# A change to a kernel

A Trainium2 kernel in Tile. Each change is traced through the code before it is run; then its result is given, and at the end why.

## The inputs

From the reference program:

~~~python
D_MODEL = 2048
BATCH = 1
SEQ = 256
DEPTH = 2
D_FF = 4 * D_MODEL
NORM_EPS = 1e-6
MLA_HEADS = 8
MLA_Q_RANK = 512
MLA_KV_RANK = 512
MLA_NOPE_DIM = 128
MLA_ROPE_DIM = 64
MLA_V_DIM = 128
ROPE_THETA = 10000.0
Q_BLOCK = 128
MOBA_HEADS = 8
MOBA_HEAD_DIM = 128
MOBA_BLOCK = 256
MOBA_TOPK = 3
MOBA_Q_CHUNK = 16
DIL_WINDOWS = (128, 512, 2048)
DIL_RATES = (1, 4, 16)
N_DIL = 3
DIL_HEADS_PER_GROUP = 4
DIL_HEAD_DIM = 128
SWA_Q_HEADS = 16
SWA_KV_HEADS = 2
SWA_HEAD_DIM = 64
SWA_WINDOW = 128
BAND = 128
EVEN_IN = MLA_Q_RANK + MLA_KV_RANK + MLA_ROPE_DIM + 3 * MOBA_HEADS * MOBA_HEAD_DIM
EVEN_OUT = MLA_HEADS * MLA_V_DIM + MOBA_HEADS * MOBA_HEAD_DIM
ODD_IN = 3 * N_DIL * DIL_HEADS_PER_GROUP * DIL_HEAD_DIM + (SWA_Q_HEADS + 2 * SWA_KV_HEADS) * SWA_HEAD_DIM
ODD_OUT = DIL_HEADS_PER_GROUP * DIL_HEAD_DIM + SWA_Q_HEADS * SWA_HEAD_DIM
kernel_name = "hybrid_mla_moba_dilated_swa_trunk"
_drawn_inputs = setup_inputs
def setup_inputs(seed: int = 0) -> dict:
    key = jax.random.key(seed)
    ks = jax.random.split(key, 15)
    n_even = (DEPTH + 1) // 2
    n_odd = DEPTH // 2
    f32 = jnp.float32
    def w(k, shape, fan_in):
        return jax.random.normal(k, shape, f32) * fan_in ** -0.5
    def gain(k, shape):
        return 1.0 + 0.05 * jax.random.normal(k, shape, f32)
    return {
        "x": jax.random.normal(ks[0], (BATCH, SEQ, D_MODEL), f32),
        "attn_norm": gain(ks[1], (DEPTH, D_MODEL)),
        "mlp_norm": gain(ks[2], (DEPTH, D_MODEL)),
        "w_up": w(ks[3], (DEPTH, D_MODEL, D_FF), D_MODEL),
        "w_down": w(ks[4], (DEPTH, D_FF, D_MODEL), D_FF),
        "ev_w_in": w(ks[5], (n_even, D_MODEL, EVEN_IN), D_MODEL),
        "ev_q_norm": gain(ks[6], (n_even, MLA_Q_RANK)),
        "ev_w_uq": w(ks[7], (n_even, MLA_Q_RANK, MLA_HEADS * (MLA_NOPE_DIM + MLA_ROPE_DIM)), MLA_Q_RANK),
        "ev_kv_norm": gain(ks[8], (n_even, MLA_KV_RANK)),
        "ev_w_ukv": w(ks[9], (n_even, MLA_KV_RANK, MLA_HEADS * (MLA_NOPE_DIM + MLA_V_DIM)), MLA_KV_RANK),
        "ev_w_out": w(ks[10], (n_even, EVEN_OUT, D_MODEL), EVEN_OUT),
        "od_w_in": w(ks[11], (n_odd, D_MODEL, ODD_IN), D_MODEL),
        "od_sinks": 0.5 * jax.random.normal(ks[12], (n_odd, SWA_Q_HEADS), f32),
        "od_w_out": w(ks[13], (n_odd, ODD_OUT, D_MODEL), ODD_OUT),
        "final_norm": gain(ks[14], (D_MODEL,)),
    }
def setup_inputs(seed=0):
    import zlib
    import numpy as np
    out = dict(_drawn_inputs(seed))
    spreads = {}
    factors = {'ev_q_norm': 8.0, 'ev_kv_norm': 5.621, 'od_sinks': 10.608}
    for name, (base, spread) in spreads.items():
        noise = np.random.default_rng([zlib.crc32(name.encode()), seed]).standard_normal(out[name].shape)
        drawn = base * np.exp(spread * noise) if base else spread * noise
        out[name] = __import__('jax').numpy.asarray(drawn.astype(out[name].dtype))
    for name, factor in factors.items():
        out[name] = (out[name] * factor).astype(out[name].dtype)
    return out
~~~

## The kernel

This version passes the check below. Parts that the changes do not touch are left out, as marked.

~~~python
import math
from contextlib import ExitStack
import numpy as np
import concourse.bass as bass
import concourse.tile as tile
from concourse import mybir
from concourse._compat import with_exitstack
F32 = mybir.dt.float32
F32R = mybir.dt.float32r
BF16 = mybir.dt.bfloat16
AF = mybir.ActivationFunctionType
OP = mybir.AluOpType
X = mybir.AxisListType.X
P = 128
T = 256
D = 2048
KT = D // P
# ... lines 18 to 20 left out
RAW_BUFS, HI_BUFS, LO_BUFS = 3, 5, 4
def slopes(n):
    return [float(2.0 ** (-8.0 * (i + 1) / n)) for i in range(n)]
class Jobs:
    def __init__(self, budget):
        self.t, self.budget = 0, budget
        self.jobs, self.done, self.owner = [], set(), {}
    def spawn(self, gen, keys=(), delay=0, pe=0.0):
        job = [gen, self.t + delay, pe, False, None]
        self.jobs.append(job)
        for k in keys:
            self.owner[k] = job
    def step(self, job):
        job[3] = True
        try:
            delay, pe, *ready = next(job[0])
            job[1], job[2], job[4] = self.t + delay, pe, ready[0] if ready else None
        except StopIteration:
            self.jobs.remove(job)
        job[3] = False
    def need(self, key):
        rounds = 0
        while key not in self.done:
            last = self.owner[key]
            for job in list(self.jobs):
                if job in self.jobs and not job[3]:
                    self.step(job)
                if key in self.done or job is last and rounds < 8:
                    break
            rounds += 1
    def tick(self):
        used = 0.0
        for job in list(self.jobs):
            while job in self.jobs and job[1] <= self.t:
                if job[4] and not job[4]():
                    break
                if job[2] and used and used + job[2] > self.budget:
                    break
                used += job[2]
                self.step(job)
        self.t += 1
    def drain(self):
        while self.jobs:
            self.step(self.jobs[0])
class Ring:
    def __init__(self, jobs, bufs):
        self.jobs, self.bufs, self.keys = jobs, bufs, []
    def full(self):
        return len(self.keys) >= self.bufs and self.keys[-self.bufs] not in self.jobs.done
    def take(self, key):
        if self.full():
            self.jobs.need(self.keys[-self.bufs])
        self.keys.append(key)
class Unit:
    def __init__(self, load):
        self.load, self.users, self.raw = load, 0, None
class Chunk:
    def __init__(self, unit, kts, views, prep=None, prods=()):
        self.unit, self.kts, self.views, self.prep, self.prods = unit, kts, views, prep, prods
        unit.users += 1
class Block:
    def __init__(self, kind, chunks, mov, done, tiles=2, take=None, extra=None):
        self.extra = extra
        self.kind, self.chunks, self.mov, self.done, self.tiles = kind, chunks, mov, done, tiles
        self.total = len(chunks) if kind == "S" else sum(len(c.kts) for c in chunks)
        self.take = take
        self.count, self.ps = 0, None
@with_exitstack
def trunk(ctx, tc, x, attn_norm, mlp_norm, w_up, w_down, ev_w_in, ev_q_norm, ev_w_uq, ev_kv_norm,
          ev_w_ukv, ev_w_out, od_w_in, od_sinks, od_w_out, final_norm, c_perm, c_rope, c_dist, out):
    nc = tc.nc
# ... lines 92 to 98 stand in the diff
    need = jobs.need
    act = nc.scalar.activation
    tt = nc.vector.tensor_tensor
    stt = nc.vector.scalar_tensor_tensor
    mm = nc.tensor.matmul
# ... lines 104 to 110 stand in the diff
        act(dst[:, :, 0:T], src, AF.Copy, scale=scale)
        tt(dst[:, :, T:], src, f32(dst[:, :, 0:T]), op=OP.subtract)
    xr = x.rearrange("b (t p) d -> p (b t) d", p=P)
    xin, early = [], []
    NG = 72
    gT = res.tile([P, NG], F32, name="gT")
    g_both = tmp.tile([P, 2, P], F32, name="t", bufs=3)
    g_first, g_rest = g_both[0:16, 0], g_both[0:56, 1]
    rows = "l (k p) -> (l k) p"
    nc.scalar.dma_start(g_first, attn_norm[0:1].rearrange(rows, p=P))
# ... lines 121 to 123 left out
    ident, perm = misc[:, 0], misc[:, 1]
    warm = tmp.tile([P, 512], BF16, name="t", bufs=3)
    nc.vector.memset(warm, 0.0)
    ones = res.tile([P, 2], F32, name="ones")
    nc.vector.memset(ones, 1.0)
    nc.vector.tensor_scalar(ident, jp, 0.0, None, op0=OP.is_equal)
    nc.gpsimd.dma_start(g_rest[0:16], attn_norm[1:2].rearrange(rows, p=P))
    nc.gpsimd.dma_start(g_rest[16:48], mlp_norm.rearrange(rows, p=P))
    nc.gpsimd.dma_start(g_rest[48:52], ev_q_norm.rearrange(rows, p=P))
    nc.gpsimd.dma_start(g_rest[52:56], ev_kv_norm.rearrange(rows, p=P))
# ... lines 134 to 141 stand in the diff
        if "warm" not in st:
            st["warm"] = banks()[:, 0]
        ps = st["warm"]
        for _ in range(n):
            mm(ps, warm[:, 0:P], warm, start=True, stop=True)
    def load_x(b):
        nc.sync.dma_start(xin[b], xr[:, :, b * T:(b + 1) * T])
    def gains(src, n, c):
        ps = side()
        nc.tensor.transpose(ps[:, 0:n], src, ident[0:n, 0:n])
# ... lines 152 to 155 left out
    xs_all = res.tile([P, KT, 2 * T], F32R, name="xs")
    def new_phase():
        st["acc"] = res.tile([P, 2, T], F32, name="acc", bufs=1)
        st["n"] = st.get("n", 0) + 1
    def make_xs(b, g0):
        xs = xs_all[:, 2 * b:2 * b + 2]
        for j in range(2):
            g = gT[:, g0 + 2 * b + j:g0 + 2 * b + j + 1]
            act(xs[:, j, 0:T], xT[b][:, j], AF.Copy, scale=g)
            stt(xs[:, j, T:], xT[b][:, j], g, f32(xs[:, j, 0:T]), op0=OP.mult, op1=OP.subtract)
        jobs.done.add(("xs", st["n"], b))
        squares(b)
    def squares(b):
        acc = st["acc"]
        if b == 0:
            act(acc, xT[b], AF.Square)
        else:
            t = temp()
            act(t, xT[b], AF.Square)
            tt(acc, acc, t, op=OP.add)
            if b == 7:
                tt(acc[:, 0], acc[:, 0], acc[:, 1], op=OP.add)
    def sum_squares(acc, ms, size):
        ps = side()
        for tok in range(2):
            mm(ps[:, tok:tok + 1], acc[:, 0, tok * P:(tok + 1) * P], ones[:, 0:1], start=True, stop=True)
        nc.vector.tensor_scalar(ms, ps[:, 0:2], 1.0 / size, EPS, op0=OP.mult, op1=OP.add)
    def broadcast(r, rB):
        ps = side()
        for tok in range(2):
            nc.tensor.transpose(ps[:, tok * P:(tok + 1) * P], r[:, tok:tok + 1].to_broadcast([P, P]), ident)
        act(rB, ps[:, 0:T], AF.Copy)
    def norm_job(n, power, fill_ms=None):
        acc = st["acc"]
# ... lines 190 to 199 left out
        st["r"] = r
        yield 1, 1
        rB = res.tile([P, T], F32, name="rB", bufs=2)
        broadcast(r, rB)
        st["rB"] = rB
        jobs.done.add(("rB", n))
    def start_norm(power, fill_ms=None):
        n = st["n"]
        jobs.spawn(norm_job(n, power, fill_ms), keys=[("rB", n)], delay=2, pe=1)
# ... lines 209 to 216 left out
        jobs.spawn(x_job(b, g0, power), keys=[("xs", st["n"], b)])
        jobs.step(jobs.owner[("xs", st["n"], b)])
    def xs_of(n):
        def mov(kt):
            need(("xs", n, kt // 2))
            return xs_all[:, kt]
        return mov
    def w_chunks(w, c0, groups, width=512):
        view = w.rearrange("(k p) c -> p k c", p=P)
        parts = [[] for _ in range(width // T)]
        for ks in groups:
            n = len(ks)
            def load(raw, a=ks[0], n=n):
                nc.sync.dma_start(raw[:, 0:n * width].rearrange("p (k c) -> p k c", c=width),
                                  view[:, a:a + n, c0:c0 + width])
            unit = Unit(load)
            for i, part in enumerate(parts):
                def views(raw, dst, n=n, i=i):
                    return [(dst[:, 0:n * T].rearrange("p (k c) -> p k c", c=T),
                             raw[:, 0:n * width].rearrange("p (k c) -> p k c", c=width)[:, :, i * T:(i + 1) * T])]
                part.append(Chunk(unit, ks, views))
        return parts
    def fours(n):
        return [list(range(k, k + 4)) for k in range(0, n, 4)]
# ... lines 241 to 243 left out
    def evac(ps, dst, scale=None, rB=None):
# ... lines 245 to 253 left out
    def scores(pairs, dist, cs, u):
        for h in range(2):
            ps = side()
            n = len(pairs[h])
            for i, (q, k) in enumerate(pairs[h]):
                mm(ps[:, 0:P], q[:, 0:P], k[:, 0:P], start=(i == 0), stop=(i == n - 1))
            for i, (q, k) in enumerate(pairs[h]):
                mm(ps[:, P:3 * P], q[:, P:T], k, start=(i == 0), stop=(i == n - 1))
            stt(u[:, h], dist, cs[h], ps[:, 0:3 * P], op0=OP.mult, op1=OP.add)
# ... lines 263 to 269 left out
    def normalise(u, rl):
        for h in range(2):
            nc.vector.tensor_scalar(u[:, h, 0:P], u[:, h, 0:P], rl[:, 0, h:h + 1], None, op0=OP.mult)
            nc.vector.tensor_scalar(u[:, h, P:], u[:, h, P:], rl[:, 1, h:h + 1], None, op0=OP.mult)
    def transpose_p(u):
        for h in range(2):
            ps = side()
            for i in range(3):
                nc.tensor.transpose(ps[:, i * P:(i + 1) * P], u[:, h, i * P:(i + 1) * P], ident)
            act(u[:, h], ps[:, 0:3 * P], AF.Copy)
    def att_job(pool, ring, pairs, dist, cs, v, dst, key, sink=None, wait=None):
        while ring.full():
            yield 1, 2, lambda: not ring.full()
        ring.take(key)
# ... lines 284 to 289 left out
        if sink is not None:
            nsk = sink.unsqueeze(1).to_broadcast([P, 2, 2])
            tt(nm, nm, nsk, op=OP.min)
            e = pool.tile([P, 2, 2], F32, name="e", bufs=4)
            tt(e, nm, nsk, op=OP.subtract)
# ... lines 295 to 299 left out
        if sink is not None:
            tt(l, l, e, op=OP.add)
# ... lines 302 to 312 left out
        if late:
            yield 1, 1
        dst = dst()
        ps = side()
        n = dst.shape[1]
        for h in range(2):
            o = ps[:, (h % n) * T:(h % n + 1) * T]
            mm(o, v[0](h, 0), u[:, h, 0:T], start=(n == 2 or h == 0), stop=False)
            mm(o[:, P:T], v[0](h, 1), u[:, h, T:3 * P], start=False, stop=(n == 2 or h == 1))
        split_into(dst, ps[:, 0:n * T].rearrange("p (n t) -> p n t", t=T))
# ... lines 323 to 329 stand in the diff
    def consume(block, i, hi, lo):
        if block.kind == "S":
            return consume_products(block, i, hi, lo)
        if block.ps is None:
            block.ps = (block.take or banks)()
        ps, tiles, kts = block.ps, block.tiles, block.chunks[i].kts
        hi = hi[:, 0:len(kts) * tiles * P].rearrange("p (k c) -> p k c", c=tiles * P)
        lo = lo[:, 0:len(kts) * tiles * P].rearrange("p (k c) -> p k c", c=tiles * P)
        if block.kind == "N":
            order = [(n, tok) for n in range(len(kts)) for tok in range(2)]
        elif block.kind == "last" and block.count + len(kts) == block.total:
            order = [(n, j) for j in range(tiles) for n in range(len(kts))]
        else:
            order = [(n, j) for n in range(len(kts)) for j in range(tiles)]
        if block.extra and block.count + len(kts) == block.total:
            block.extra(ps)
        for n, j in order:
            m = block.mov(kts[n])
            first, last = block.count + n == 0, block.count + n == block.total - 1
            if block.kind == "N":
                o = ps[:, j, 0:T]
                xh, xl = m[:, j * P:(j + 1) * P], m[:, T + j * P:T + (j + 1) * P]
                mm(o, xh, hi[:, n], start=first, stop=False)
                mm(o, xh, lo[:, n], start=False, stop=False)
                mm(o, xl, hi[:, n], start=False, stop=last)
# ... lines 355 to 363 stand in the diff
                mm(ps[j], lo[:, n, c], m[:, 0:T], start=False, stop=last)
            else:
                if not last:
                    mm(ps[:, j], hi[:, n, c], m, start=first, stop=False)
                mm(ps[:, j, 0:T], lo[:, n, c], m[:, 0:T], start=False, stop=False)
                if last:
                    mm(ps[:, j], hi[:, n, c], m, start=False, stop=True)
        block.count += len(kts)
        if block.count == block.total:
            block.done(ps)
    def consume_products(block, i, hi, lo):
# ... lines 375 to 394 stand in the diff
        if block.count == block.total:
            block.done("s1", block.ps["s1"])
    def even_mixer():
        g_attn, g_mlp = 0, 32
        pool_ctx = ExitStack()
        E = {}
        phase = {}
        def open_pool():
            open_banks(pool_ctx, "even_ps")
            pool = E["pool"] = pool_ctx.enter_context(tc.tile_pool(name="even", bufs=1, reuse_waits="tile"))
            early.extend(pool.tile([P, 512], F32, name="mla", bufs=rings["mla"].bufs) for _ in range(2))
# ... lines 406 to 418 left out
        def qkv(key, name="qkv"):
            rings[name].take(key)
            return E["pool"].tile([P, 2, T], F32, name=name, bufs=rings[name].bufs)
        n0 = 1
        mov = xs_of(n0)
        def lat_done(name, b, g0):
            def done(ps):
                lat = E[name, b] = qkv(name)
                evac(ps, lat)
                if b == 1:
                    jobs.spawn(lat_job(name, g0), keys=[name], delay=2)
            return done
        def lat_job(name, g0):
            pool = E["pool"]
            while not jobs.done >= ({("rB", n0)} if name == "latq" else {("rB", n0), "latq sums"}):
                yield 1, 0
            acc = E["pool"].tile([P, 2, T], F32, name="lacc", bufs=1)
            for b in range(2):
                lat = E[name, b]
                tt(lat, lat, st["rB"][:, None, :].to_broadcast([P, 2, T]), op=OP.mult)
                if b == 0:
                    act(acc, lat, AF.Square)
                else:
                    t = temp()
                    act(t, lat, AF.Square)
                    tt(acc, acc, t, op=OP.add)
                    tt(acc[:, 0], acc[:, 0], acc[:, 1], op=OP.add)
# ... lines 446 to 449 left out
            jobs.done.add(name + " sums")
# ... lines 451 to 453 left out
            rB = tmp.tile([P, T], F32, name="lrB", bufs=1)
            broadcast(r, rB)
            for b in range(2):
                lat = E[name, b]
                for j in range(2):
                    stt(lat[:, j], lat[:, j], gT[:, g0 + 2 * b + j:g0 + 2 * b + j + 1], rB,
                        op0=OP.mult, op1=OP.mult)
# ... lines 461 to 469 left out
        first = [[0], [1], [2, 3], [4, 5], [6, 7]] + fours(KT)[2:]
# ... lines 471 to 476 left out
        def kpe_views(a):
            def views(raw, dst):
                dv = dst.rearrange("p (k d c) -> p k d c", d=2, c=64)
                rv = raw[:, a * 64:(a + 8) * 64].rearrange("p (k c) -> p k c", c=64)
                return [(dv[:, :, d], rv) for d in range(2)]
# ... lines 482 to 493 left out
        def kpe_done(ps):
# ... lines 495 to 500 left out
            def job():
                rotate(kp, 1, [(slice(0, 64), E["kA"][0:64].unsqueeze(1)),
                               (slice(64, 128), E["kB"][64:128].unsqueeze(1))])
                jobs.done.add("kpe")
                yield 1, 0
            jobs.spawn(job(), keys=["kpe"], delay=2, pe=1)
        unit = Unit(kpe_load)
        add(Block("T", [Chunk(unit, list(range(a, a + 8)), kpe_views(a)) for a in (0, 8)], mov, kpe_done, tiles=1))
# ... lines 509 to 511 left out
        def dst(i):
# ... lines 513 to 517 left out
        def moba(pr):
            S = {"v": []}
# ... lines 520 to 523 left out
            def dk(ps):
                q, k = S["q"], qkv(("scores", key))
                evac(ps, k, rB=st["rB"])
                jobs.spawn(att_job(E["pool"], rings["u"], [[(q[:, h], k[:, h])] for h in range(2)], E["dist"][:, 0],
                                   [-sl8[2 * pr + h] for h in range(2)], S["v"], lambda: dst(4 + pr), key, wait="mla done" if pr >= 2 else None),
                           keys=[key, ("scores", key)], delay=2, pe=2)
# ... lines 530 to 538 left out
        def cut(view, pr, width, a, b):
            def views(raw, dst):
                rv = raw[:, 0:8 * width].rearrange("p (k h c) -> p k h c", h=2, c=width)
                return [(dst[:, 0:8 * (b - a)].rearrange("p (k h c) -> p k h c", h=2, c=b - a), rv[:, :, :, a:b])]
            return views
        def mla(pr):
            S = {"v": []}
# ... lines 546 to 551 left out
            def d_rope(ps):
# ... lines 553 to 556 left out
                def job():
                    rotate(qp, 1, [(slice(0, P), qp)])
                    jobs.done.add(("qp", pr))
                    yield 1, 0
# ... lines 561 to 564 left out
            def dk(ps):
                q, k = S["q"], qkv(("scores", key), "mla")
                evac(ps, k)
                def job():
                    def ready():
                        return jobs.done >= {"kpe", ("qp", pr)}
                    while not ready():
                        yield 1, 2, ready
                    qp = S["qp"][:, 0]
                    yield from att_job(E["pool"], rings["u"], [[(q[:, 0], k[:, 0]), (qp, E["kA"])],
                                                               [(q[:, 1], k[:, 1]), (qp, E["kB"])]], E["dist"][:, 1],
                                       [-1.0, -1.0], S["v"], lambda: dst(pr), key)
                    if pr == 3:
                        jobs.done.add("mla done")
# ... lines 579 to 584 left out
            return [Block("T", [Chunk(u_q, kl, cut(uq, pr, 192, 128, 192))], lat_mov("latq"), d_rope, tiles=1),
                    Block("T", [Chunk(u_q, kl, cut(uq, pr, 192, 0, 128))], lat_mov("latq"), dq),
                    Block("T", [Chunk(u_kv, kl, cut(ukv, pr, 256, 0, 128))], lat_mov("latkv"), dk),
                    Block("N", [Chunk(u_kv, kl, cut(ukv, pr, 256, 128, 256))], lat_mov("latkv"), dv)]
        for half in range(2):
# ... lines 590 to 610 left out
    def odd_mixer():
        g_mlp = 48
        n0 = 3
        pool_ctx = ExitStack()
        E = {}
        mov = xs_of(n0)
        ring_u = Ring(jobs, 2)
        def open_pool():
            open_banks(pool_ctx, "odd_ps")
            pool = E["pool"] = pool_ctx.enter_context(tc.tile_pool(name="odd", bufs=1, reuse_waits="tile"))
# ... lines 621 to 634 left out
        def kv_done(ps):
# ... lines 636 to 638 left out
            def job():
                nc.vector.tensor_copy(E["kA"][0:64], kv[0:64, 0])
                nc.vector.tensor_copy(E["kB"][64:128], kv[64:128, 0])
                s = side()
                for tok in range(2):
                    nc.tensor.transpose(s[:, tok * P:(tok + 1) * P], kv[:, 1, tok * P:(tok + 1) * P], ident)
                sv = s[:, 0:T].rearrange("p (t c) -> p t c", c=P)
                act(E["vA"][:, :, 0:64], sv[:, :, 0:64], AF.Copy)
                act(E["vB"][:, :, 64:128], sv[:, :, 64:128], AF.Copy)
                jobs.done.add("skv")
                yield 1, 0
# ... lines 650 to 652 left out
        def swa(ii):
            view = od_w_in.rearrange("(k p) c -> p k c", p=P)
            chunks = [[], []]
            for ks in fours(KT):
# ... lines 657 to 661 left out
                unit = Unit(load)
                for h in range(2):
                    def views(raw, dst, h=h):
                        rv = raw.rearrange("p (k v h g c) -> p k v h g c", k=4, v=2, h=2, g=2)
                        dv = dst.rearrange("p (k g v c) -> p k g v c", k=4, g=2, v=2)
                        return [(dv[:, :, g], rv[:, :, :, h, g]) for g in range(2)]
                    chunks[h].append(Chunk(unit, ks, views))
            def done(h):
                def f(ps):
# ... lines 671 to 674 left out
                    for hh in range(2):
# ... lines 676 to 678 left out
                        jobs.spawn(att_job(E["pool"], ring_u, [[(q[:, hh], E["kA"])], [(q[:, hh], E["kB"])]],
# ... lines 680 to 682 left out
                                   keys=[("od", j)], delay=2, pe=2)
# ... lines 684 to 689 left out
        def dil(sp):
            S = {}
# ... lines 692 to 737 left out
            def dv(g):
                def done(ps):
                    v = S["v", g] = tile_("qd", [P, 2, T], 6)
                    for tok in range(2):
                        act(v[:, tok], ps[:, tok, 0:T], AF.Copy, scale=st["r"][:, tok:tok + 1])
                    if g == 2:
                        jobs.spawn(pv_job(), keys=[("oc", sp)], delay=1, pe=2)
                return done
            def pv_job():
                need(("dp", sp))
                ps = side()
                o = ps.rearrange("p (h t) -> p h t", t=T)
                for h in range(2):
                    for g in range(3):
                        v, u = S["v", g], S["u", g]
                        mm(o[:, h], v[:, 0, h * P:(h + 1) * P], u[:, h, 0:T], start=(g == 0), stop=False)
                        mm(o[:, h, P:T], v[:, 1, h * P:(h + 1) * P], u[:, h, T:3 * P], start=False, stop=(g == 2))
# ... lines 755 to 760 left out
        for g, i in [(g, i) for g in range(3) for i in range(2)] + [(g, 2) for g in range(3)]:
            c = w_chunks(od_w_in, 1536 * i + 512 * g, fours(KT))
            pair(Block(A[i][0], c[0], mov, A[i][1](g)), Block(B[i][0], c[1], mov, B[i][1](g)))
        def o_chunks(c0):
            parts = w_chunks(od_w_out, c0, [list(range(4))])
            extra = [[], []]
            for a in (0, 4):
                def load(raw, a=a):
                    rv = raw.rearrange("p (k c) -> p k c", c=512)
# ... lines 770 to 773 left out
                unit = Unit(load)
                for i in range(2):
                    extra[i].append(Chunk(unit, [4 + a + k for k in range(4)], parts[i][0].views))
            return [e + p for e, p in zip(extra, parts)]
# ... lines 778 to 780 left out
                return oC[kt // 2][:, kt % 2]
            need(("od", kt - 4))
            return oD[kt - 4][:, 0]
        out_proj(o_chunks, o_mov, g_mlp)
        return open_pool, pool_ctx.close
    def mlp(layer, last):
        n0 = 2 + 2 * layer
        mov = xs_of(n0)
        g_next = 16
        pool_ctx = ExitStack()
# ... lines 791 to 796 stand in the diff
            for i in range(2):
                c = slice(i * D // 2, (i + 1) * D // 2)
# ... lines 799 to 817 stand in the diff
                    h = E["pool"].tile([P, 7, 2 * P], F32R, name="hs", bufs=2 * nb)
# ... lines 819 to 824 stand in the diff
                        tt(r[:, 5], r[:, 4], r[:, 1], op=OP.subtract)
                        tt(r[:, 7], r[:, 3], r[:, 5], op=OP.subtract)
                        act(h[:, :, 0:P], r[:, 1:8], AF.Copy)
                        tt(h[:, :, P:], r[:, 1:8], f32(h[:, :, 0:P]), op=OP.subtract)
                    hs[grp, b] = h
                    jobs.done.add(("h", layer, grp, b))
                    yield 1, 0
                jobs.spawn(job(), keys=[("h", layer, grp, b)], delay=1)
            return f
        def product_chunks(wd, c0):
            view = wd.rearrange("(k p) c -> p k c", p=P)
            chunks = []
            for a in range(0, W // P, 4):
                def load(raw, a=a):
                    nc.sync.dma_start(raw.rearrange("p (k c) -> p k c", c=512), view[:, a:a + 4, c0:c0 + 512])
                unit = Unit(load)
# ... lines 841 to 888 stand in the diff
            g = hs["sum", cb] = E["pool"].tile([P, 2, 2, T], F32, name="sum", bufs=2)
            for tok, half, src in ((0, 0, p4), (0, 1, p7), (1, 0, p2), (1, 1, p3)):
                nc.gpsimd.dma_start(g[:, tok, half], src)
            jobs.done.add(("sum", cb))
        def add_sums(b):
            def f(ps):
                need(("sum", b // 2))
                g = hs["sum", b // 2]
                for j in range(2):
                    o = ps[j] if isinstance(ps, list) else ps[:, j]
                    for tok in range(2):
                        mm(o[:, tok * P:(tok + 1) * P], g[:, tok, b % 2, j * P:(j + 1) * P], ident,
                           start=False, stop=False)
            return f
        def down_done(b):
            def f(ps):
# ... lines 905 to 911 stand in the diff
                else:
                    x_done(b, g_next, 2)
            return f
        def eights(w, c0, n):
            view = w.rearrange("(k p) c -> p k c", p=P)
            chunks = []
            for a in range(0, n, 8):
                def load(raw, a=a):
                    nc.sync.dma_start(raw.rearrange("p (k c) -> p k c", c=T), view[:, a:a + 8, c0:c0 + T])
                unit = Unit(load)
                for h in range(2):
                    def views(raw, dst, h=h):
                        return [(dst, raw[:, h * 1024:(h + 1) * 1024])]
# ... lines 925 to 933 stand in the diff
                return hs[grp, pr]
            blocks = [Block("S", product_chunks(down[grp * W:(grp + 1) * W], cb * 512), mov, products_done(grp, cb))
                      for cb in range(4)]
            return [(block, i) for block in blocks for i in range(len(block.chunks))]
        stream.extend(up_list(0))
        for grp in range(NGRP - 1):
            s, u = product_list(grp), up_list(grp + 1)
            for i in range(len(u)):
                stream.extend(s[2 * i:2 * i + 2] + u[i:i + 1])
        def h_mov(kt):
            need(("h", layer, NGRP - 1, kt // 2))
            return hs[NGRP - 1, kt // 2][:, kt % 2]
        wd = down[FF - W:]
        for b in range(8):
            if last and b == 7:
                add(Block("last", eights(wd, b * T, W // P), h_mov, lambda ps: last_block(E, ps), take=take_last,
                          extra=add_sums(b)))
            else:
                add(Block("U", eights(wd, b * T, W // P), h_mov, down_done(b), take=take_up, extra=add_sums(b)))
        return open_pool, pool_ctx.close
    def final_block(E, b):
        if b == 0:
            new_phase()
            st["o"] = res.tile([P, 2, D], F32, name="xs")
        def job():
            yield 2, 1
            squares(b)
            if b == 6:
                acc = st["acc"]
                tt(acc[:, 0], acc[:, 0], acc[:, 1], op=OP.add)
            ps = side()
            pv = ps.rearrange("p (t c) -> p t c", c=T)
            for tok in range(2):
                for j in range(2):
                    nc.tensor.transpose(pv[:, tok, j * P:(j + 1) * P], xT[b][:, j, tok * P:(tok + 1) * P], ident)
            fn = E["fn"](b * T, T)
            tt(st["o"][:, :, b * T:(b + 1) * T], pv, fn[:, None, :].to_broadcast([P, 2, T]), op=OP.mult)
        jobs.spawn(job())
        jobs.step(jobs.jobs[-1])
    def last_block(E, ps):
        jobs.drain()
        o, acc, xl = st["o"], st["acc"], xT[7]
        t, sq = temp(), temp()
        for j in range(2):
# ... lines 978 to 984 stand in the diff
        def turn_out(j):
            for tok in range(2):
                nc.tensor.transpose(turn[:, j * T + tok * P:j * T + (tok + 1) * P], xl[:, j, tok * P:(tok + 1) * P], ident)
            c0 = 7 * T + j * P
            tt(o[:, :, c0:c0 + P], turn[:, j * T:(j + 1) * T].rearrange("p (t c) -> p t c", c=P),
               E["fn"](c0, P)[:, None].to_broadcast([P, 2, P]), op=OP.mult)
        add_up(acc[:, 0], True, False)
        turn_out(0)
        add_up(sq[:, 0], False, False)
        add_up(sq[:, 1], False, True)
        ms = tmp.tile([P, 2], F32, name="ms", bufs=2)
        nc.vector.tensor_scalar(ms, sums[:, :, 0], 1.0 / D, EPS, op0=OP.mult, op1=OP.add)
# ... lines 997 to 1000 left out
        W = D // 4
        for q in range(4):
            c = slice(q * W, (q + 1) * W)
            nc.vector.tensor_scalar(o[:, 0, c], o[:, 0, c], r[:, 0:1], None, op0=OP.mult)
            act(o[:, 1, c], o[:, 1, c], AF.Copy, scale=r[:, 1:2])
# ... lines 1006 to 1008 left out
    for f in (even_mixer, lambda: mlp(0, False), odd_mixer, lambda: mlp(1, True)):
        a = len(stream)
        phases.append((a,) + tuple(f()))
    starts = {p[0]: i for i, p in enumerate(phases)}
    total = len(stream)
    his, los = {}, {}
    units = []
    for block, c in stream:
        if block.chunks[c].unit not in units[-2:]:
            units.append(block.chunks[c].unit)
    at = {"load": 0, "free": 0, "hi": 0, "lo": 0}
    def load_to(n):
        while at["load"] < min(n, len(units)):
            unit = units[at["load"]]
            n = at["load"]
            unit.raw = early[n] if n < len(early) else wts.tile([P, 2048], F32, name="raw", bufs=RAW_BUFS)
            unit.load(unit.raw)
            at["load"] += 1
    def views(i, dst):
        block, c = stream[i]
        chunk = block.chunks[c]
        return chunk.views(chunk.unit.raw, dst)
    def hi_to(n):
        while at["hi"] < min(n, total):
            i = at["hi"]
            his[i] = wts.tile([P, 1024], F32R, name="hi", bufs=HI_BUFS)
            prep = stream[i][0].chunks[stream[i][1]].prep
            if prep:
                prep()
            for d, r in views(i, his[i]):
                act(d, r, AF.Copy)
            at["hi"] += 1
    def lo_to(n):
        while at["lo"] < min(n, total):
            i = at["lo"]
            los[i] = wts.tile([P, 1024], F32R, name="lo", bufs=LO_BUFS)
            for (d, r), (h, _) in zip(views(i, los[i]), views(i, his[i])):
                tt(d, r, f32(h), op=OP.subtract)
            at["lo"] += 1
            unit = stream[i][0].chunks[stream[i][1]].unit
            unit.users -= 1
            if unit.users == 0:
                at["free"] += 1
                load_to(max(at["free"], len(early)) + RAW_BUFS)
# ... lines 1053 to 1055 left out
    def chunk(i):
        block, c = stream[i]
# ... lines 1058 to 1072 left out
        act(h, x_k, AF.Copy, scale=g)
# ... lines 1074 to 1115 left out
    for i in range(START):
        chunk(i)
        blocks = beside.get(i, [])
# ... lines 1119 to 1127 left out
    jobs.spawn(x_sums(), keys=["sums"], delay=3)
# ... lines 1129 to 1135 left out
        block, c = stream[i]
# ... lines 1137 to 1143 left out
def _constants():
    perm = np.eye(P, dtype=np.float32)[np.arange(P) ^ 32]
    half = 32
# ... lines 1147 to 1157 left out
def kernel(**inputs):
# ... lines 1159 to 1163 left out
    for name in _INS + list(consts):
# ... lines 1165 to 1168 left out
        args.append(nc.dram_tensor(name, a.shape, mybir.dt.from_np(a.dtype), kind="ExternalInput").ap())
# ... lines 1170 to 1174 left out
~~~

## The check

Each version is built for the chip and then run in the instruction-level simulator with its race detector on. The run must end, and the outputs must be finite and agree with the reference within bounds. A version can fail by a data race, a semaphore race, a deadlock, NaN or inf, wrong values, a read of memory that it has not written, or a refusal by the build. The simulator fills memory that was never written with NaN and refuses most reads of bytes that still belong to an earlier tile. Tile gives a tile its slot at its first write; tiles of one tag take their slots in the order in which the code first writes them, while other ready work may be reordered; a deadlock over slots is found when the kernel is built.

## Change 1, to the kernel above

~~~diff
--- before.py
+++ after.py
@@ -92,7 +92,6 @@
     wts = ctx.enter_context(tc.tile_pool(name="wts", bufs=1))
     res = ctx.enter_context(tc.tile_pool(name="res", bufs=1))
     tmp = ctx.enter_context(tc.tile_pool(name="tmp", bufs=1))
-    psum = ctx.enter_context(tc.tile_pool(name="psum", bufs=1, space=bass.MemoryType.PSUM))
     dram = ctx.enter_context(tc.tile_pool(name="dram", bufs=1, space=bass.MemoryType.DRAM))
     ctx.enter_context(tc.manual_schedule())
     jobs = Jobs(2)
@@ -104,7 +103,7 @@
     def f32(ap):
         return ap.bitcast(F32)
     def side():
-        return psum.tile([P, 512], F32, name="side", bufs=2)
+        return st["side"]()
     def temp():
         return tmp.tile([P, 2, T], F32, name="t", bufs=3)
     def split_into(dst, src, scale=1.0):
@@ -134,8 +133,9 @@
     nc.gpsimd.dma_start(perm, c_perm)
     st = {}
     def open_banks(pool_ctx, name):
-        st["banks"] = pool_ctx.enter_context(
+        pool = st["banks"] = pool_ctx.enter_context(
             tc.tile_pool(name=name, bufs=1, space=bass.MemoryType.PSUM, reuse_waits="tile"))
+        st["side"] = lambda: pool.tile([P, 512], F32, name="side", bufs=2)
     def banks(name="mm", bufs=3):
         return st["banks"].tile([P, 2, 512], F32, name=name, bufs=bufs)
     def keep_warm(n):
@@ -323,7 +323,7 @@
         jobs.done.add(key)
     stream = []
     X11, X22, X12, S1, S2, S3, S4 = range(7)
-    HOME = {1: ("s0", 0), 2: ("s0", 1), 3: ("s0", 2), 5: ("s1", 0), 7: ("s1", 1), 6: ("s1", 2), 4: ("s1", 3)}
+    HOME = {1: ("s0", 0), 2: ("s0", 1), 3: ("s0", 2), 8: ("s0", 3), 5: ("s1", 0), 7: ("s1", 1), 6: ("s1", 2), 4: ("s1", 3)}
     def add(block):
         for i in range(len(block.chunks)):
             stream.append((block, i))
@@ -355,9 +355,10 @@
                 continue
             c = slice(j * P, (j + 1) * P)
             if block.kind == "U":
-                mm(ps[:, j], hi[:, n, c], m[:, 0:T], start=first and j == 0, stop=False)
-                mm(ps[:, j], hi[:, n, c], m[:, T:], start=False, stop=False)
-                mm(ps[:, j], lo[:, n, c], m[:, 0:T], start=False, stop=last and j == 1)
+                o = ps[:, j, 0:T]
+                mm(o, hi[:, n, c], m[:, 0:T], start=first, stop=False)
+                mm(o, hi[:, n, c], m[:, T:], start=False, stop=False)
+                mm(o, lo[:, n, c], m[:, 0:T], start=False, stop=last)
             elif block.kind == "last":
                 mm(ps[j], hi[:, n, c], m[:, 0:T], start=first, stop=False)
                 mm(ps[j], hi[:, n, c], m[:, T:], start=False, stop=False)
@@ -375,20 +376,17 @@
         chunk = block.chunks[i]
         if block.ps is None:
             block.ps = {}
-        n = len(chunk.prods)
-        hi = hi[:, 0:n * 2 * T].rearrange("p (o q c) -> p o q c", q=2, c=T)
-        lo = lo[:, 0:n * 2 * T].rearrange("p (o q c) -> p o q c", q=2, c=T)
-        for o, (a, prod) in enumerate(chunk.prods):
+        for o, (m, a, pr, prod) in enumerate(chunk.prods):
             half, at = HOME[prod]
             if half not in block.ps:
                 block.ps[half] = banks(half, 1)
             ps = block.ps[half].rearrange("p b c -> p (b c)")[:, at * T:(at + 1) * T]
-            for q, pr in enumerate(chunk.kts):
-                x = block.mov(pr)
-                first, last = block.count < 4 and q == 0, block.count >= block.total - 4 and q == 1
-                mm(ps, x[:, a, 0:P], hi[:, o, q], start=first and at % 2 == 0, stop=False)
-                mm(ps, x[:, a, 0:P], lo[:, o, q], start=False, stop=False)
-                mm(ps, x[:, a, P:], hi[:, o, q], start=False, stop=last and (at % 2 == 1 or prod == 3))
+            bank = [(c, n) for c, ch in enumerate(block.chunks) for n, pd in enumerate(ch.prods)
+                    if HOME[pd[3]][0] == half and HOME[pd[3]][1] // 2 == at // 2]
+            x, w = block.mov(pr), slice(m * T, (m + 1) * T)
+            mm(ps, x[:, a, 0:P], hi[:, w], start=(i, o) == bank[0], stop=False)
+            mm(ps, x[:, a, 0:P], lo[:, w], start=False, stop=False)
+            mm(ps, x[:, a, P:], hi[:, w], start=False, stop=(i, o) == bank[-1])
         block.count += 1
         if block.count == block.total - 2:
             block.done("s0", block.ps["s0"])
@@ -791,6 +789,11 @@
         E = {}
         def open_pool():
             open_banks(pool_ctx, f"mlp{layer}_ps")
+            turn = [0]
+            def free_half():
+                turn[0] ^= 1
+                return banks(f"s{turn[0]}", 1)[:, 0]
+            st["side"] = free_half
             E["pool"] = pool_ctx.enter_context(tc.tile_pool(name=f"mlp{layer}", bufs=1, reuse_waits="tile"))
         def load_gain():
             fn = [E["pool"].tile([P, D // 2], F32, name=n) for n in ("w13", "w24")]
@@ -799,19 +802,23 @@
                 nc.gpsimd.dma_start(fn[i], final_norm[c].unsqueeze(0).to_broadcast([P, D // 2]))
             E["fn"] = lambda c0, n: fn[c0 // (D // 2)][:, c0 % (D // 2):c0 % (D // 2) + n]
         NGRP = 8
+        PLAIN = (3,)
         W = FF // NGRP
         nb = W // T
         up, down = w_up[layer], w_down[layer]
-        sums = [dram.tile([P, 7 * T], F32, name=f"sums{layer}_{cb}") for cb in range(4)]
+        sums = [dram.tile([P, 8 * T], F32, name=f"sums{layer}_{cb}") for cb in range(4)]
         hs = {}
         def take_up():
-            return st["banks"].tile([P, 2, T], F32, name="up", bufs=2)
+            return banks("up", 2)
         def take_last():
-            return [banks(f"s{j}", 1)[:, 0, 0:T] for j in range(2)]
+            ps = banks("up", 2)
+            return [ps[:, j, 0:T] for j in range(2)]
         def up_done(grp, b):
             def f(ps):
                 t = temp()
-                act(t, ps, AF.Relu)
+                act(t, ps[:, :, T:], AF.Copy)
+                tt(t, ps[:, :, 0:T], t, op=OP.add)
+                act(t, t, AF.Relu)
                 r = E["pool"].tile([P, 8, P], F32, name="hr", bufs=1)
                 act(r[:, 0:4].rearrange("p (j k) t -> p j (k t)", j=2), t, AF.Square)
                 def job():
@@ -819,6 +826,9 @@
                     if grp == NGRP - 1:
                         h = h.rearrange("p o t -> p (o t)")[:, 0:4 * T].rearrange("p (j t) -> p j t", j=2)
                         split_into(h, r[:, 0:4].rearrange("p (j k) t -> p j (k t)", j=2))
+                    elif b in PLAIN:
+                        act(h[:, 0:4, 0:P], r[:, 0:4], AF.Copy)
+                        tt(h[:, 0:4, P:], r[:, 0:4], f32(h[:, 0:4, 0:P]), op=OP.subtract)
                     else:
                         tt(r[:, 4], r[:, 0], r[:, 2], op=OP.add)
                         tt(r[:, 6], r[:, 1], r[:, 0], op=OP.subtract)
@@ -841,48 +851,75 @@
                 made = {}
                 def blocks(raw):
                     return raw.rearrange("p (q k h c) -> p q k h c", q=2, k=2, c=T)
-                def four(t):
-                    return t.rearrange("p (o q c) -> p o q c", o=2, q=2)
-                def prep13(unit=unit, made=made):
+                def prep13(unit=unit, made=made, nq=sum(a // 2 + q not in PLAIN for q in range(2))):
                     w = blocks(unit.raw)
-                    t = made[13] = E["pool"].tile([P, 1024], F32, name="w13")
-                    tt(four(t), w[:, :, :, 1].rearrange("p q k c -> p k q c"),
-                       w[:, :, 0].rearrange("p q h c -> p h q c"), op=OP.subtract)
-                def prep24(unit=unit, made=made):
+                    t = made[13] = E["pool"].tile([P, 1024], F32, name="w13")[:, 0:2 * nq * T]
+                    tt(t.rearrange("p (o q c) -> p o q c", o=2, q=nq), w[:, 0:nq, :, 1].rearrange("p q k c -> p k q c"),
+                       w[:, 0:nq, 0].rearrange("p q h c -> p h q c"), op=OP.subtract)
+                def prep24(unit=unit, made=made, nq=sum(a // 2 + q not in PLAIN for q in range(2))):
                     w = blocks(unit.raw)
-                    t = made[24] = E["pool"].tile([P, 1024], F32, name="w24")
-                    tt(four(t)[:, 0], four(made[13])[:, 1], w[:, :, 0, 0], op=OP.add)
-                    tt(four(t)[:, 1], w[:, :, 1, 0], four(t)[:, 0], op=OP.subtract)
-                def plain(raw, dst):
-                    return [(four(dst), blocks(raw)[:, :, :, 0].rearrange("p q k c -> p k q c"))]
-                def single(raw, dst):
-                    return [(dst[:, 0:512].rearrange("p (q c) -> p q c", q=2), blocks(raw)[:, :, 1, 1])]
-                def of(name, made=made):
-                    return lambda raw, dst: [(dst, made[name])]
-                ks = [a // 2, a // 2 + 1]
-                chunks += [Chunk(unit, ks, plain, prods=((X11, 1), (X12, 2))),
-                           Chunk(unit, ks, single, prods=((S4, 3),)),
-                           Chunk(unit, ks, of(13), prep13, ((S1, 5), (S3, 7))),
-                           Chunk(unit, ks, of(24), prep24, ((S2, 6), (X22, 4)))]
+                    t = made[24] = E["pool"].tile([P, 1024], F32, name="w24")[:, 0:2 * nq * T]
+                    t2, t4 = (t.rearrange("p (o q c) -> p o q c", o=2, q=nq)[:, i] for i in range(2))
+                    t3 = made[13].rearrange("p (o q c) -> p o q c", o=2, q=nq)[:, 1]
+                    tt(t2, t3, w[:, 0:nq, 0, 0], op=OP.add)
+                    tt(t4, w[:, 0:nq, 1, 0], t2, op=OP.subtract)
+                def views_of(*parts, made=made):
+                    def views(raw, dst):
+                        at, out = 0, []
+                        for n, src in parts:
+                            out.append((dst[:, at * T:(at + n) * T].rearrange("p (o c) -> p o c", c=T), src(blocks(raw))))
+                            at += n
+                        return out
+                    return views
+                def column(w):
+                    return w[:, :, :, 0].rearrange("p q k c -> p (q k) c")
+                prs = [a // 2, a // 2 + 1]
+                prod = [q for q in range(2) if prs[q] not in PLAIN]
+                plain = [q for q in range(2) if prs[q] in PLAIN]
+                nq = len(prod)
+                one, two, three, four_ = [], [], [], []
+                for q in range(2):
+                    if q in prod:
+                        one += [(2 * q, X11, prs[q], 1), (2 * q + 1, X12, prs[q], 2)]
+                    else:
+                        one += [(2 * q, 1, prs[q], 2), (2 * q + 1, 3, prs[q], 2),
+                                (2 * q, 0, prs[q], 4), (2 * q + 1, 2, prs[q], 4)]
+                rest = [(nq, lambda w, nq=nq: w[:, 0:nq, 1, 1])] if nq else []
+                two += [(i, S4, prs[q], 3) for i, q in enumerate(prod)]
+                for i, q in enumerate(plain):
+                    m = nq + 2 * i
+                    rest.append((2, lambda w, q=q: w[:, q, :, 1]))
+                    two += [(m, 1, prs[q], 3), (m + 1, 3, prs[q], 3), (m, 0, prs[q], 8), (m + 1, 2, prs[q], 8)]
+                chunks += [Chunk(unit, prs, views_of((4, column)), prods=one),
+                           Chunk(unit, prs, views_of(*rest), prods=two)]
+                if nq:
+                    def made_views(name, made=made, nq=nq):
+                        return lambda raw, dst: [(dst[:, 0:2 * nq * T], made[name])]
+                    for i, q in enumerate(prod):
+                        three += [(i, S1, prs[q], 5), (nq + i, S3, prs[q], 7)]
+                        four_ += [(i, S2, prs[q], 6), (nq + i, X22, prs[q], 4)]
+                    chunks += [Chunk(unit, prs, made_views(13), prep13, three),
+                               Chunk(unit, prs, made_views(24), prep24, four_)]
             return chunks
         def products_done(grp, cb):
             def f(half, ps):
-                n = 3 if half == "s0" else 4
-                stage = E["pool"].tile([P, 4 * T], F32, name="stage", bufs=2)[:, 0:n * T]
-                act(stage, ps.rearrange("p b c -> p (b c)")[:, 0:n * T], AF.Copy)
-                to = sums[cb][:, 0:n * T] if half == "s0" else sums[cb][:, 3 * T:]
+                stage = E["pool"].tile([P, 4 * T], F32, name="stage", bufs=2)
+                act(stage, ps.rearrange("p b c -> p (b c)"), AF.Copy)
+                to = sums[cb][:, 0:4 * T] if half == "s0" else sums[cb][:, 4 * T:]
                 if grp == 0:
                     nc.gpsimd.dma_start(to, stage)
                 else:
                     nc.gpsimd.dma_start(to, stage, accum_op=OP.add)
                 if grp == NGRP - 2 and half == "s1":
                     jobs.spawn(combine(cb), keys=[("sum", cb)], delay=2)
-                    if last and cb == 3:
-                        load_gain()
+                    if cb == 3:
+                        st["side"] = lambda: banks("s0", 1)[:, 0]
+                        if last:
+                            load_gain()
             return f
         def combine(cb):
-            p1, p2, p3, p5, p7, p6, p4 = (sums[cb][:, i * T:(i + 1) * T] for i in range(7))
-            for step in (((p2, p1), (p6, p1)), ((p7, p6),), ((p6, p5), (p4, p7)), ((p3, p6), (p7, p5))):
+            p1, p2, p3, p8, p5, p7, p6, p4 = (sums[cb][:, i * T:(i + 1) * T] for i in range(8))
+            for step in (((p2, p1), (p6, p1)), ((p7, p6),), ((p6, p5), (p4, p7), (p8, p5)), ((p3, p6), (p7, p8))):
                 for to, src in step:
                     nc.gpsimd.dma_start(to, src, accum_op=OP.add)
                 yield 2, 0
@@ -905,7 +942,7 @@
                 need(("rB", n0))
                 t = temp()
                 rB = E.setdefault("rB", st["rB"])
-                tt(t, ps, rB[:, None, :].to_broadcast([P, 2, T]), op=OP.mult)
+                tt(t, ps[:, :, 0:T], rB[:, None, :].to_broadcast([P, 2, T]), op=OP.mult)
                 tt(xT[b], xT[b], t, op=OP.add)
                 if last:
                     final_block(E, b)
@@ -925,9 +962,12 @@
                     chunks.append(Chunk(unit, list(range(a + 4 * h, a + 4 * h + 4)), views))
             return chunks
         def up_list(grp):
-            blocks = [Block("U", eights(up, grp * W + b * T, KT), mov, up_done(grp, b), take=take_up)
-                      for b in range(nb)]
-            return [(block, i) for block in blocks for i in range(len(block.chunks))]
+            order = []
+            for b in range(0, nb, 2):
+                c = w_chunks(up, grp * W + b * T, fours(KT))
+                two = [Block("T", c[i], mov, up_done(grp, b + i), take=take_up) for i in range(2)]
+                order += [(block, i) for i in range(len(c[0])) for block in two]
+            return order
         def product_list(grp):
             def mov(pr):
                 need(("h", layer, grp, pr))
@@ -978,7 +1018,7 @@
             tt(t[:, j], ps[j], E["rB"], op=OP.mult)
             tt(xl[:, j], xl[:, j], t[:, j], op=OP.add)
             act(sq[:, j], xl[:, j], AF.Square)
-        sums, turn = banks("s0", 1), side()
+        sums, turn = banks("s1", 1), side()
         def add_up(a, first, last):
             for tok in range(2):
                 mm(sums[:, tok, 0:1], a[:, tok * P:(tok + 1) * P], ones[:, 0:1], start=first, stop=last)
~~~

### Trace

1. The diff, hunk by hunk.
 - 92: the kernel-wide PSUM pool `psum` is removed.
 - 104: `side()` becomes `st["side"]()`.
 - 134: `open_banks` sets `st["side"]` to tag "side", bufs=2, in the phase's pool.
 - 323: `HOME` gains product 8 at ("s0", 3).
 - 355: kind "U" writes `ps[:, j, 0:T]`, with start per j.
 - 375: `consume_products` takes (m, a, pr, prod) and computes start/stop per bank.
 - 791: the mlp `side` alternates tags "s1" and "s0".
 - 799: `PLAIN = (3,)`; `sums` is 8T wide; "up" becomes [P,2,512]; `take_last` uses one "up" tile.
 - 819 and 826: `up_done` adds two halves; pair 3 stores plain h.
 - 841: `product_chunks` is rewritten; `products_done` stages 4T; `combine` has eight parts.
 - 905, 925, 978: the down read is sliced, up blocks become paired "T" blocks, and the last sums use "s1".

2. PSUM space. A bank is 2 KiB per partition, and there are 8. A [P,2,512] F32 tile takes two banks. In the even and odd phases, "mm" with bufs=3 takes 6 and "side" with bufs=2 takes 2, so 8. In mlp, "up" with bufs=2 takes 4, "s0" 2 and "s1" 2, so 8. Tag "side" in an mlp pool has no tile, because `st["side"]` is overwritten by `free_half` right after `open_banks`. The sum is exactly 8. It holds provided "mm" is never used in mlp: up, down and last all pass `take=take_up` or `take_last`, and "S" blocks use `banks(half, 1)`.

3. Is `st["side"]` set before its first use? `gains` calls `side()`, and `keep_warm` calls `banks()`, which already needed `st["banks"]`. The call sites of `gains` and the open calls are in lines left out. `banks()` in the warm path needs an open pool in any case, but the order against `gains` is not printed.

4. Pool turnover: is a bank read after its pool closed? Each phase closes before the next opens, with `reuse_waits="tile"`, so new tiles wait for old accessors. `side()` looks up `st` at call time. A job still live at a phase change would take a slot from the new pool, which is legal. A job holding a side tile across a yield would need the old pool; in the printed code each side use finishes without a yield.

5. Up blocks as "T". `w_chunks` with width 512 gives two parts; for b=0 and b=2 (nb = 1024/256 = 4), each part has four chunks of four kts. In order, each `fours` unit serves two blocks, so two "up" tiles are open together: exactly bufs=2. The stream interleaves `s[2*i:2*i+2] + u[i:i+1]`. `len(u)` = 2·4·2 = 16, as before (4 blocks × 2 eights × 2 halves = 16). So s must have at most 32 entries.

6. The product list length. a runs 0 and 4 over W//P = 8, so there are two units per cb. Unit a=0 has prs 0 and 1, nq=2, four chunks. Unit a=4 has prs 2 and 3, nq=1, four chunks. Eight per cb times 4 is 32, so slices `2*i` to 32 cover all of it.

7. The "T" path: `mm(ps[:, j], hi, m)` writes all 512 columns as hi·xh and hi·xl, with start on the first kt and its own bank per j. The lo product goes to 0:T. `up_done` copies `ps[:, :, T:]` to t, then adds `ps[:, :, 0:T]`. One PSUM input in that VectorE op, since t is SBUF; legal.

8. The rB factor: is it lost in up? Relu squared of unscaled sums was used before, and `down_done` multiplies by rB. Unchanged.

9. "U" for down: o = `ps[:, j, 0:T]`, bank j, start=first per j. Tile [P,2,512] puts each j in its own bank. The order is (n, j), so for n=0 both j start with first True. `add_sums` runs before the last chunk's matmuls with start=False on `ps[:, j]`, `o[:, tok*P...]` within 0:T, after the count has passed the first chunk: `block.count + len(kts) == block.total`, total 8, chunks of 4, so on the second chunk. Fine.

10. Product algebra, plain pair 3. `h[:, 0:4]` holds r[0..3] hi in 0:P and lo in P:. r is (j, k): index 2j+k is ff tile j, token half k. Chunk one: `column` gives w[:, q, k, h=0], slots 2q and 2q+1. For q=1 (pair 3), (2,1→a=1,pr 3,prod 2),(3,3,prod 2),(2,0,prod 4),(3,2,prod 4). So p2 receives token 1 half 0, p4 token 0 half 0. In `combine_job`, (0,0,p4), (0,1,p7), (1,0,p2), (1,1,p3): g[tok, half]. Matches.

11. The post-adds. Steps: p2+=p1, p6+=p1; p7+=p6; p6+=p5, p4+=p7, p8+=p5; p3+=p6, p7+=p8. Here is the question: does p4 hold only pair 3's plain term plus the products? p4 gains p7 as before. p2 plain is unaffected, being final at p2+p1, and p2 feeds nothing. p3 plain goes to (1,1): p3+=p6. Plain for (0,1) is p8, reaching p7 only after p4 took p7. p7 final = p7+p6+p1+p5+p8. The old version gave p7+=p5, so equal plus p8. Correct.

12. Within a step, `p6+=p5` and `p8+=p5` both read p5; `p4+=p7` reads p7. Step three's destinations are p6, p4, p8; sources p5, p7, p5. Last step: p3 from p6, p7 from p8. Disjoint regions of one tile, with Tile tracking deps.

13. Chunk two for pair 3: rest for a=4 is nq=1 block w[:,0:1,1,1] (slot 0), then two of w[:,q=1,:,1] in slots 1 and 2. two = (0,S4,pr2,3),(1,1,pr3,3),(2,3,pr3,3),(1,0,pr3,8),(2,2,pr3,8). Slot m=nq+0=1. `w[:, q, :, 1]` is [p, k, c], two slots. For nq=2, `w[:, 0:2, 1, 1]` is [p, 2, c]. Widths 2·T or 3·T ≤ 1024. Views return lists zipped identically for hi and lo.

14. The made tiles: w13 is [P,1024] sliced to 2·nq·T. The lambda late binding: prep defaults bind `nq`, `unit`, `made`; `a` is evaluated at definition. `views_of` calls `src(blocks(raw))`, `blocks` is closed over per iteration but stateless. `column` is likewise. `made_views` binds. Tag w13 is also `fn`'s name, [P,1024] with the same size D//2 = 1024; unchanged.

15. Start and stop per bank. `bank` lists (c, n) whose HOME shares half and at//2. s0 bank 0: prods 1, 2; bank 1: prods 3, 8. s1 bank 0: 5, 7; bank 1: 6, 4. For s1 bank 1, the first is chunk one of...

 In stream order: chunk indices for unit a=0 are 0..3, for a=4 are 4..7. s1 bank 1's first is chunk 3, prod 6; its last is chunk 7. But prod 4 also occurs in chunk 4, between. Bank s0 bank 1's first is chunk 1 (prod 3), its last is chunk 5's prod 8. s0 bank 0: chunk 0 to chunk 4. `done("s0")` fires when count is total−2 = 6, after chunk 5. All s0 work is in chunks 0,1,4,5. Good. One start clears the bank's bits; later first writes of the other column region find them clear and overwrite, as the Trainium skill's PSUM page states. prod 8 is first written in chunk 5: bits cleared at chunk 1, so overwrite.

16. Deadlock over "s0"/"s1": `free_half` takes a slot of the single-buffered accumulators from a job running while a product block is open.

 When is `side()` called in the mlp phase before cb 3 of group 6? `norm_job` of n0 (`start_norm`) calls `sum_squares` and `broadcast`, early, during `up_list(0)` of 16 chunks with no products open; its delay is 2. From a product block's first chunk until its done, a `side` tile of the same tag would wait for a release by a stage copy that comes later in code order, but on TensorE queue order the side matmul sits before the block's later matmuls: a cycle.

17. The norm's key is needed where? The norm's key is not needed in mlp group 0. The spawn has delay=2 and the steps yield 1; `jobs.tick` presumably runs once per chunk (left out). So side uses land within roughly the first ten chunks, before chunk 16, where the first product enters. The previous phase's jobs, if late, share that window.

18. After `cb == 3` of group 6: done("s1") sets `st["side"]` to "s0" only. "s1" is then used by `sums` in `last_block`, "s0" by `final_block`'s `side` and `turn`. At that point s0 of cb 3 has been staged. In mlp 0, `x_done` → norm sums for the next phase run from the "s0" lambda or the next pool's side. `sums` is [P,2,512], [:, tok, 0:1]: one bank per tok, so first per tok. `turn` is `banks("s0",1)[:, 0]`, [P,512]; j·T + tok·P reaches 512. `jobs.drain()` ran before, so no other s0 tile is live.

19. `take_last`: one "up" tile, `ps[:, j, 0:T]` each in its own bank; "last" starts `first` per j. The order for the final chunk finishes j=0 first; the ps list is handled by `add_sums`. Reads of j=0's bank while the PE writes j=1's bank touch separate banks; any tile-wide dependency only orders more.

20. `sums` DRAM: eight parts, `products_done` writes 0:4T and 4T:8T in group 0, all written: prod 8 is produced in every group because pair 3 is plain in every group under 7. Stage is full 4T. `hr` index: r[:, 4..7] unused for plain; h[:, 4:7] unwritten for b=3, and pair 3 reads a in 0..3 only.

21. X11, X22, X12, S1.. = 0..6 index h[:, :, ] = r[:, 1:8]; for plain h[:, 0:4] = r[:, 0:4], indices 0..3 used. Consistent with step 10.

22. SBUF changes: t tiles and stage are the same size. `act(t, ps[:, :, T:])` then `tt` in place and an in-place Relu: same shape, elementwise.

23. Forecast. No fault is established. The riskiest access is the side tile in "s0"/"s1", closed by the norm's delays ending before chunk 16 and by the switch at cb 3; the left-out tick and norm lines leave some doubt of a slot deadlock. A pass is forecast.

Verdict before the run: it passes the check (chance of passing: 73 in 100).

### Result

The version deadlocked.

~~~text
DeadlockException: Deadlock detected!
Tile raw_3732 (needed by I-3733, InstDMACopy from kernel.py::849) is waiting for a slot of tag 'raw' (without tag= or offset=, a tile's tag is its name) of pool 'wts' (bufs=3); all of that tag's slots are held by raw_3575, raw_3629, raw_3671.
Tile hr_3719 (needed by I-3720, InstActivation from kernel.py::823) is waiting for a slot of tag 'hr' (without tag= or offset=, a tile's tag is its name) of pool 'mlp0' (bufs=1); all of that tag's slots are held by hr_3693.
If the tiles on a line above must be live at the same time, raise bufs= for their tag or give some of them another tag.
  line 1211, in kernel: with tile.TileContext(nc) as tc:
~~~

## Trying a fix

`hr_3719`, wanted by I-3720 at line 823, the Square in `up_done`, waits for the only `hr` slot, held by `hr_3693`. `up_list` now alternates two "T" blocks, so in `up_list(0)` stream places 6 and 7 finish b=0 and b=1. The first `up_done` spawns its reader of `r` at time t, due at t+1; the next `tick` still tests t. The second Square is thus traced before the first job's `act(h...)`, behind it in the ScalarE queue: a cycle. Line 849's wait, `raw_3732` on `raw_3575`, `raw_3629` and `raw_3671`, is likely its consequence. A repair can trace the earlier reader before the next `hr` write. Stepping that one job does so without more SBUF; `need` could step other jobs early. Later groups put two product chunks between the finishes. No other printed tile shows this slip.

~~~diff
--- before.py
+++ after.py
@@ -816,4 +816,6 @@
         def up_done(grp, b):
             def f(ps):
+                if b and ("h", layer, grp, b - 1) not in jobs.done:
+                    jobs.step(jobs.owner["h", layer, grp, b - 1])
                 t = temp()
                 act(t, ps[:, :, T:], AF.Copy)
~~~

The previous job's reads of `r` now always precede the next `hr` write, in both mlp phases. The job marks its key before its only yield, so one step suffices, and the membership test prevents a second. No tile, slot or byte is added. What remains is a fault hidden behind this one: a side tile in `s0` or `s1` meeting an open product block, through left-out norm and tick lines. The printed algebra and bank starts recount correctly, so a pass is favoured. Chance of passing: 76 in 100.

The patched version passed the check.

The pass confirms the `hr` cycle and that the `raw` wait was its consequence. The patch cures the fault and gives up no part of the change; it was not run on a chip. That only one `tick` falls between the two finishes rests on the left-out loop. "always precede" is too wide: `if b and` skips b=0, which the entries between groups protect. Two `hr` slots would be another place, at 4 KiB more per partition, if SBUF is freed for them elsewhere.

## Why change 1 failed

A tile's slot is free only after all its readers, so with `bufs=1` each reader that is on the in-order queue of the next write to the tag, or waits for work on that queue, needs that work issued before the write. Here the `act` into `h` is on that queue, and the `tt` that reads `r` after it waits for it. ScalarE is such a queue: under `tc.manual_schedule()` it issues its instructions in the order in which the code writes them, and the Trainium skill's PSUM page calls it strict FIFO. Before the change the blocks of group 0 ended four entries apart, longer than the `delay=1` of the job that reads `r`.

On a chip. The build stops while the instructions are being ordered, so no program exists and nothing reaches a chip.

The trace in hindsight. Step 5 saw that two "up" tiles are open together and counted only their slots. It did not follow both `done` calls to `hr`, whose `bufs=1` stands in `up_done`. Step 20 met `hr` for its indices alone, and step 16 sought a slot deadlock only over "s0" and "s1". Missing was the spacing of two finishes, set against the job's delay; `spawn`, `tick` and the order in `up_list` are printed.

Step 10 names `combine_job`; the code has `combine`. Step 17 closed its window on "presumably" and "roughly the first ten chunks", an estimate and no count. The slot cycle that step 16 raised over `side` did not arise: its lines are unchanged in the patched version, which built and passed.

To carry over. When a change brings the finishes of two blocks closer together in the stream, compare their new spacing with the delay of the job that reads each single-buffered tile their `done` writes.
